# A change to a kernel

A Trainium2 kernel in Tile. Each change is traced through the code before it is run; then its result is given, and at the end why.

## The inputs

From the reference program:

~~~python
D_MODEL = 1024
BATCH = 1
SEQ = 1024
DEPTH = 1
N_HEADS = 8
N_KV_HEADS = 2
HEAD_DIM = 64
Q_WIDTH = N_HEADS * HEAD_DIM
KV_WIDTH = N_KV_HEADS * HEAD_DIM
ROPE_THETA = 500000.0
ROT_FRACTION = 4
IDX_HEADS = 8
IDX_DIM = 64
IDXQ_WIDTH = IDX_HEADS * IDX_DIM
TOPK_MAX = 256
Q_BLOCK = 128
CONV_DIM = 512
CONV_WIDTH = 3
N_BRANCHES = 2
IN_SPLIT_SIZES = (Q_WIDTH, KV_WIDTH, KV_WIDTH, IDXQ_WIDTH, IDX_DIM, IDX_HEADS,
                  CONV_DIM, CONV_DIM, CONV_DIM, N_BRANCHES * D_MODEL)
IN_WIDTH = Q_WIDTH + 2 * KV_WIDTH + IDXQ_WIDTH + IDX_DIM + IDX_HEADS + 3 * CONV_DIM + N_BRANCHES * D_MODEL
N_GROUPS = 4
EXPERTS_PER_GROUP = 8
N_EXPERTS = N_GROUPS * EXPERTS_PER_GROUP
EXPERT_TOPK = 2
D_EXPERT = 512
EXPERT_BLOCK = 128
LN_EPS = 1e-5
DEEPNORM_ALPHA = (2 * DEPTH) ** 0.25
DEEPNORM_BETA = (8 * DEPTH) ** -0.25
kernel_name = "hybrid_dsa_shortconv_hmoe_block"
_drawn_inputs = setup_inputs
def setup_inputs(seed: int = 0) -> dict:
    key = jax.random.key(seed)
    ks = jax.random.split(key, 20)
    nrm = jax.random.normal
    L = DEPTH
    v_lo = Q_WIDTH + KV_WIDTH
    v_hi = v_lo + KV_WIDTH
    w_in = nrm(ks[1], (L, D_MODEL, IN_WIDTH), jnp.float32) * D_MODEL ** -0.5
    w_in = w_in.at[:, :, v_lo:v_hi].multiply(DEEPNORM_BETA)
    return {
        "x": nrm(ks[0], (BATCH, SEQ, D_MODEL), jnp.float32),
        "w_in": w_in,
        "gate_bias": 0.01 * nrm(ks[2], (L, N_BRANCHES * D_MODEL), jnp.float32),
        "w_attn_up": nrm(ks[3], (L, Q_WIDTH, D_MODEL), jnp.float32) * Q_WIDTH ** -0.5 * DEEPNORM_BETA,
        "w_conv_up": nrm(ks[4], (L, CONV_DIM, D_MODEL), jnp.float32) * CONV_DIM ** -0.5 * DEEPNORM_BETA,
        "conv_w": nrm(ks[5], (L, CONV_WIDTH, CONV_DIM), jnp.float32) * CONV_WIDTH ** -0.5,
        "w_out": nrm(ks[6], (L, D_MODEL, D_MODEL), jnp.float32) * D_MODEL ** -0.5 * DEEPNORM_BETA,
        "ln1_g": 1.0 + 0.02 * nrm(ks[7], (L, D_MODEL), jnp.float32),
        "ln1_b": 0.02 * nrm(ks[8], (L, D_MODEL), jnp.float32),
        "router_group_w": nrm(ks[9], (L, D_MODEL, N_GROUPS), jnp.float32) * D_MODEL ** -0.5,
        "router_group_b": 0.01 * nrm(ks[10], (L, N_GROUPS), jnp.float32),
        "router_expert_w": nrm(ks[11], (L, N_GROUPS, D_MODEL, EXPERTS_PER_GROUP), jnp.float32) * D_MODEL ** -0.5,
        "router_expert_b": 0.01 * nrm(ks[12], (L, N_GROUPS, EXPERTS_PER_GROUP), jnp.float32),
        "w_gate_e": nrm(ks[13], (L, N_EXPERTS, D_MODEL, D_EXPERT), jnp.float32) * D_MODEL ** -0.5,
        "w_up_e": nrm(ks[14], (L, N_EXPERTS, D_MODEL, D_EXPERT), jnp.float32) * D_MODEL ** -0.5,
        "w_down_e": nrm(ks[15], (L, N_EXPERTS, D_EXPERT, D_MODEL), jnp.float32) * D_EXPERT ** -0.5 * DEEPNORM_BETA,
        "ln2_g": 1.0 + 0.02 * nrm(ks[16], (L, D_MODEL), jnp.float32),
        "ln2_b": 0.02 * nrm(ks[17], (L, D_MODEL), jnp.float32),
    }
def setup_inputs(seed=0):
    import zlib
    import numpy as np
    out = dict(_drawn_inputs(seed))
    spreads = {}
    factors = {'gate_bias': 41.528,
     'w_attn_up': 3.267,
     'router_group_b': 8.0,
     'router_expert_b': 21.19,
     'ln2_g': 8.152,
     'ln2_b': 8.206}
    for name, (base, spread) in spreads.items():
        noise = np.random.default_rng([zlib.crc32(name.encode()), seed]).standard_normal(out[name].shape)
        drawn = base * np.exp(spread * noise) if base else spread * noise
        out[name] = __import__('jax').numpy.asarray(drawn.astype(out[name].dtype))
    for name, factor in factors.items():
        out[name] = (out[name] * factor).astype(out[name].dtype)
    return out
~~~

## The kernel

This version passes the check below. Parts that the changes do not touch are left out, as marked.

~~~python
import math
from contextlib import ExitStack, contextmanager
import numpy as np
import concourse.bass as bass
import concourse.tile as tile
from concourse import mybir
F32 = mybir.dt.float32
F32R = mybir.dt.float32r
I16 = mybir.dt.int16
U16 = mybir.dt.uint16
I32 = mybir.dt.int32
AF = mybir.ActivationFunctionType
OP = mybir.AluOpType
AX = mybir.AxisListType
P = 128
S = 1024
D = 1024
KT = D // P
NB = S // P
NH = 8
HD = 64
NE = 32
DE = 512
TOPK = 256
LN_EPS = 1e-5
ALPHA = 2.0 ** 0.25
NEG = -1.0e30
NOVF = 15
QUOTA = {"w": 5, "c": 8, "a": 3, "g": 3}
LATE = 20000
AHEAD = 2
BATCH = 6
SPARE = (5, 6, 11, 16, 21, 26)
SPAGES = 8
PREFETCH = 6
FINE = 10
ORDER = (2, 3, 6, 7, 0, 1, 4, 5)
EARLY_OUT = 5
OUT_STEP = 2
SIG = 2
ATH = 1
OHB = 8
LO0 = 2
ATAG = "c"
OUT_AT = 3
NT = 3
LAST = 4
DVE_NORM = (7,)
POOL_NORM = ()
FAST = ()
FINISH = {8: (5, 7), 9: (6,), 10: ()}
YTAG = {29: "aa", 30: "ac", 31: "cw"}
MINFILL = 400.
MINFILL0 = 800.
FILLEND = 32
ET = mybir.EngineType
class PageList:
    def __init__(self, pages):
        self.pages = pages
    def __getitem__(self, key):
        return self.pages[key[1] // 2][:, key[1] % 2]
def build(tc, I, out):
    nc = tc.nc
    es = ExitStack()
    PSUM = bass.MemoryType.PSUM
    const = es.enter_context(tc.tile_pool(name="const", bufs=1))
    dram = es.enter_context(tc.tile_pool(name="dram", bufs=1, space=bass.MemoryType.DRAM))
    ot_d = dram.tile([P, 4, S], F32, name="ot_d")
    qn_d = dram.tile([S, 512], F32, name="qn_d")
    ga_d = dram.tile([8, P, S], F32, name="ga_d")
    gc_d = dram.tile([8, P, S], F32, name="gc_d")
    h1_d = dram.tile([S, D], F32, name="h1_d")
    y_d = dram.tile([S, D], F32, name="y_d")
    def iota(shape, pattern, base, mult, name, pool=None):
        t = (pool or const).tile(shape, F32, name=name)
        nc.gpsimd.iota(t, pattern=pattern, base=base, channel_multiplier=mult,
                       allow_small_or_imprecise_dtypes=True)
        return t
    diff = iota([P, P], [[1, P]], 0, -1, "diff")
    ident = const.tile([P, P], F32, name="ident")
    nc.vector.tensor_scalar(ident, diff, 0.0, None, op0=OP.is_equal)
    identr = const.tile([P, P], F32R, name="identr")
    nc.vector.tensor_copy(identr, ident)
    bias01 = const.tile([P, 2 * P], F32, name="bias01")
    nc.vector.memset(bias01, 0.0)
    nc.vector.tensor_scalar(bias01[:, P:], diff, 0.0, NEG, op0=OP.is_gt, op1=OP.mult)
    wis = const.tile([P, NB, 8], F32, name="wis")
    big = es.enter_context(tc.tile_pool(name="big", bufs=4))
    pg = es.enter_context(tc.tile_pool(name="pg", bufs=1))
    def page(name, shape=(P, 1024), dt=F32, tag="w"):
        return pg.tile(list(shape), dt, name=name, tag=tag, bufs=QUOTA[tag])
    def prio(offset):
        @contextmanager
        def g():
            tc.cur_priority += offset
            yield
            tc.cur_priority -= offset
        return g()
    def chunk(name, shape, dt=F32R):
        return big.tile(list(shape), dt, name=name, tag="er")
    def part(name, shape, tag, bufs, dt=F32, pool=None):
        return (pool or kv).tile(list(shape), dt, name=name, tag=tag, bufs=bufs)
    exps = {}
    def split(src, hi, lo, hi_eng="act", lo_eng="dve"):
        if hi_eng == "act":
            exps["last"] = nc.scalar.activation(hi, src, AF.Copy).ins
        else:
            nc.vector.tensor_copy(hi, src)
        eng = nc.vector if lo_eng == "dve" else nc.gpsimd
        eng.tensor_tensor(lo, src, hi.bitcast(F32), op=OP.subtract)
    def load_split(src, r, h, l, lo_eng="dve"):
        nc.sync.dma_start(r, src)
        split(r, h, l, lo_eng=lo_eng)
    def mm3(ps, sh, sl, mh, ml, start, stop):
        nc.tensor.matmul(ps, sh, mh, start=start, stop=False)
        nc.tensor.matmul(ps, sh, ml, start=False, stop=False)
        return nc.tensor.matmul(ps, sl, mh, start=False, stop=stop).ins
    dp = ExitStack()
    ps = dp.enter_context(tc.tile_pool(name="ps", bufs=2, space=PSUM))
    def psf(name, shape=(P, 512), tag="f", dt=F32):
        return ps.tile(list(shape), dt, name=name, tag=tag, bufs={"f": 2, "l": 3, "tr": 2, "pv": 1}[tag])
    d0 = ExitStack()
    kv = d0.enter_context(tc.tile_pool(name="kv", bufs=1))
    def load_pair(name, i, cols, tag, w, rtag="w"):
        r = page("wr", [P, 2, cols], tag=rtag)
        h = page("wh", [P, 2, cols], F32R, tag)
        l = page("wl", [P, 2, cols], F32R, tag)
        load_split(I[name][:, 2 * i:2 * i + 2], r, h, l)
        w[0].extend((h[:, 0], h[:, 1]))
        w[1].extend((l[:, 0], l[:, 1]))
# ... lines 131 to 143 left out
    cosb = const.tile([P, NB, 16], F32, name="cosb")
    nc.sync.dma_start(cosb, I["rope"][0])
    sinb = const.tile([P, NB, 16], F32, name="sinb")
    nc.sync.dma_start(sinb, I["rope"][1])
    gbias = const.tile([P, 16], F32, name="gbias")
    nc.sync.dma_start(gbias, I["gate_bias"])
    cw = const.tile([P, 4, 3], F32, name="cw")
    nc.sync.dma_start(cw, I["conv_w"])
    kT = kv.tile([P, 3, S], F32R, name="kT")
    kiT = [page("kiT", dt=F32R, tag="g") for _ in range(2)]
    vhl = kv.tile([P, NB, 2, P], F32R, name="vhl")
    def load_nat(name, cols, tags):
        w = [], []
        for i in range(4):
            load_pair(name, i, cols, tags[i], w, "wg"[i % 2])
        return w
    def proj_nat(w, cols, t):
        p = psf("pj")
        for k in range(KT):
            mm3(p[:, :cols], xh[k][:, t * P:(t + 1) * P], xl[k][:, t * P:(t + 1) * P], w[0][k], w[1][k],
                k == 0, k == KT - 1)
        return p
    def rope(n, t, heads):
        c = cosb[:, t, :][:, None, :].to_broadcast([P, heads, 16])
        s0 = sinb[:, t, 0:8][:, None, :].to_broadcast([P, heads, 8])
        s1 = sinb[:, t, 8:16][:, None, :].to_broadcast([P, heads, 8])
        a = kv.tile([P, 8, 16], F32, name="ropea", tag="ropea", bufs=1)
        b = kv.tile([P, 8, 16], F32, name="ropeb", tag="ropeb", bufs=1)
        a, b = a[:, :heads], b[:, :heads]
        nc.gpsimd.tensor_tensor(b[:, :, 0:8], n[:, :, 8:16], s0, op=OP.mult)
        nc.gpsimd.tensor_tensor(b[:, :, 8:16], n[:, :, 0:8], s1, op=OP.mult)
        nc.gpsimd.tensor_tensor(a, n[:, :, 0:16], c, op=OP.mult)
        nc.gpsimd.tensor_tensor(n[:, :, 0:16], a, b, op=OP.add)
    def stack(n, flip=0):
        st = page("st", [P, NH, 2, HD], F32R, "a")
        n3 = n.rearrange("p (h d) -> p h d", h=NH)
        for a, h0, h1 in ((0, 0, NH - flip), (1, NH - flip, NH)):
            if h1 > h0:
                nc.vector.tensor_copy(st[:, h0:h1, a], n3[:, h0:h1])
                nc.gpsimd.tensor_tensor(st[:, h0:h1, 1 - a], n3[:, h0:h1], st[:, h0:h1, a].bitcast(F32),
                                        op=OP.subtract)
        return st
    def stack_T(st, qT, half):
        tr = psf("tr", (P, 4, P), "tr", F32R)
        for h in range(4):
            nc.tensor.transpose(tr[:, h], st[:, 4 * half + h].rearrange("p a d -> p (a d)"), identr)
        nc.scalar.activation(qT[:, 4 * half:4 * half + 4], tr, AF.Copy)
# ... lines 191 to 204 left out
        st = page("kst", [P, 5, P], F32R, "a")
# ... lines 206 to 212 left out
        tr = psf("tr", (P, 4, P), "tr", F32R)
# ... lines 214 to 217 left out
        tr = psf("tr", (P, 4, P), "tr", F32R)
# ... lines 219 to 222 left out
    for t in range(2, NB):
# ... lines 224 to 227 left out
        st = stack(qn)
        qT = page("qiT", [P, NH, P], F32R, "a")
        for half in range(2):
            stack_T(st, qT, half)
        L = (t + 1) * P
        sc = kv.tile([P, L], F32, name=f"score{t}")
# ... lines 234 to 255 left out
    junk = kv.tile([P, S], U16, name="junk")
    keys = kv.tile([P, 18 * P], U16, name="keys")
    def topk(blocks):
        ng = len(blocks)
        V = nc.vector
        def tmp(name, dt=F32):
            return const.tile([P, ng], dt, name=f"{name}{blocks[0]}")
        cnt, acc, neg, sg, off, need = [tmp(n) for n in ("cnt", "acc", "neg", "sg", "off", "need")]
        hi, lo, msk = [tmp(n, I32) for n in ("thi", "tlo", "msk")]
        L = [(t + 1) * P for t in blocks]
        key = [keys[:, sum(L[:i]):sum(L[:i + 1])] for i in range(ng)]
        def count(op, dt, c, o):
            for i in range(ng):
                V.tensor_scalar(junk[:, :L[i]], key[i].bitcast(dt), c[:, i:i + 1], None, op0=op, op1=OP.add,
                                accum_out=o[:, i:i + 1])
        def descend(name, base, dt, above=None):
            c = tmp(name)
            V.memset(c, base + 32768.0)
            for bit in range(15, -1, -1):
                count(OP.is_ge, dt, c, cnt)
                if above is not None:
                    V.tensor_tensor(cnt, cnt, above, op=OP.add)
                step = float(1 << bit)
                V.tensor_scalar(acc, cnt, TOPK - 0.5, step, op0=OP.is_ge, op1=OP.mult)
                V.scalar_tensor_tensor(c, acc, -step / 2 if bit else -1.0, c, op0=OP.add, op1=OP.add)
            return c
# ... lines 282 to 287 left out
        above = tmp("above")
        count(OP.is_gt, I16, th, above)
        V.tensor_scalar(neg, th, 0.0, None, op0=OP.is_lt)
        V.tensor_scalar(sg, neg, -2.0, 1.0, op0=OP.mult, op1=OP.add)
        V.tensor_scalar(off, neg, 65535.0, None, op0=OP.mult)
# ... lines 293 to 299 left out
        V.tensor_scalar(msk, neg, 32767.0, None, op0=OP.mult)
        V.tensor_tensor(hi, hi, msk, op=OP.bitwise_xor)
        V.tensor_scalar(hi, hi, 16, None, op0=OP.logical_shift_left)
        V.tensor_tensor(tl, tl, sg, op=OP.mult)
        V.tensor_tensor(lo, tl, off, op=OP.add)
        V.tensor_tensor(hi, hi, lo, op=OP.bitwise_or)
        for i, t in enumerate(blocks):
            s = score[t]
            T = hi.bitcast(F32)[:, i:i + 1]
# ... lines 309 to 316 left out
    def load_col(j, rtag="a"):
        r = page("cr", [P, KT, P], tag=rtag)
        h = page("ch", [P, KT, P], F32R)
        l = page("cl", [P, KT, P], F32R)
        load_split(I["w_ct"][j], r, h, l, "pool")
        return h, l
    def proj_col(j, use):
        h, l = load_col(j)
        for n in range(2):
            c = slice(n * 512, n * 512 + 512)
            p = psf("pc")
            for k in range(KT):
                mm3(p, h[:, k], l[:, k], xh[k][:, c], xl[k][:, c], k == 0, k == KT - 1)
            use(p, c)
    def load_up(name, j, late=False):
        w = page("uw", [P, 2, 4, P], F32R)
        r = page("ur", [P, 4, P], tag="a") if late else part("ur", [P, 4, P], "u", 2)
        load_split(I[name][j], r, w[:, 0], w[:, 1], "pool")
        return w
    convh, convl = [], []
    conv_y = {}
    def conv_in(i):
        cc = page("cc", tag="g")
        proj_col(3 * i, lambda p, c: nc.scalar.activation(cc[:, c], p, AF.Copy))
        proj_col(3 * i + 1, lambda p, c: nc.vector.tensor_tensor(cc[:, c], p, cc[:, c], op=OP.mult))
        y = page("y", tag="g")
        nc.vector.tensor_scalar(y, cc, cw[:, i, 2:3], None, op0=OP.mult)
        nc.vector.scalar_tensor_tensor(y[:, 1:], cc[:, :S - 1], cw[:, i, 1:2], y[:, 1:], op0=OP.mult, op1=OP.add)
        nc.vector.scalar_tensor_tensor(y[:, 2:], cc[:, :S - 2], cw[:, i, 0:1], y[:, 2:], op0=OP.mult, op1=OP.add)
        conv_y[i] = y
    def conv_out(i):
        y = conv_y[i]
        h = page("convh", dt=F32R, tag="c")
        l = page("convl", dt=F32R, tag="c")
        def gated(p, c):
            nc.vector.tensor_tensor(y[:, c], p, y[:, c], op=OP.mult)
            split(y[:, c], h[:, c], l[:, c], lo_eng="pool")
        proj_col(3 * i + 2, gated)
        convh.append(h)
        convl.append(l)
    def up_half(uw, xh, xl, n, p):
        for k in range(4):
            yield mm3(p, uw[:, 0, k], uw[:, 1, k], xh(k), xl(k), k == 0, k == 3)
    def gconv_tile(j):
        uw = load_up("w_cu", j)
        g = page("g", tag="g")
        proj_col(12 + j, lambda p, c: nc.scalar.activation(g[:, c], p, AF.Sigmoid, bias=gbias[:, 8 + j:9 + j],
                                                           scale=1.0))
        for n in range(2):
            c = slice(n * 512, n * 512 + 512)
            p = psf("pu")
            for _ in up_half(uw, lambda k: convh[k][:, c], lambda k: convl[k][:, c], n, p):
                pass
            nc.vector.tensor_tensor(g[:, c], p, g[:, c], op=OP.mult)
        nc.sync.dma_start(gc_d[j], g)
# ... lines 372 to 386 left out
    def load_att(i, c, h, l, tag):
        load_split(ot_d[:, 2 * i:2 * i + 2, c], page("ar", [P, 2, 512], tag=tag)[:, :, :c.stop - c.start], h, l)
    def merge(n):
        for _ in range(2):
            mt.append(chunk("mt", [P, 8, 2, 256]))
        ah, al = att[n]
        c = slice(n * 512, n * 512 + 512)
        for j in range(8):
            uw = load_up("w_au", j, n == 1)
            gg = page("gg", [P, 2, 512], tag="g")
            nc.sync.dma_start(gg[:, 0], ga_d[j][:, c])
            ggs.append(nc.sync.dma_start(gg[:, 1], gc_d[j][:, c]).ins)
            p = psf("pu")
            for k, m in enumerate(up_half(uw, lambda k: ah[:, k], lambda k: al[:, k], n, p)):
                if k == SIG:
                    with tc.issue_after(exps["ph"]), tc.issue_after(exps["exp"]):
                        nc.scalar.activation(gg[:, 0], gg[:, 0], AF.Sigmoid, bias=gbias[:, j:j + 1], scale=1.0)
                if k == 3:
                    nc.vector.tensor_tensor(gg[:, 0], p, gg[:, 0], op=OP.mult)
                    nc.vector.tensor_tensor(gg[:, 1], gg[:, 0], gg[:, 1], op=OP.add)
                    for q in range(2):
                        split(gg[:, 1, q * 256:(q + 1) * 256], mt[2 * n + q][:, j, 0], mt[2 * n + q][:, j, 1])
                yield
# ... lines 410 to 417 left out
    def att_query(b):
        qn = part("aqn", [P, 512], "ah", 2)
        nc.sync.dma_start(qn, qn_d[b * P:(b + 1) * P, :])
        st = stack(qn, 4)
        qTs[b] = page("qT", [P, NH, P], F32R, "a")
        for half in range(2):
            yield 512
            stack_T(st, qTs[b], half)
    probs = {}
    def att_probs(b, hp):
        L = (b + 1) * P
# ... lines 429 to 462 left out
        def products(k0, n):
            ph, pl = halves[k0]
            for i, w in enumerate((ph, pl)):
                for kk in range(n):
                    k = k0 + kk
                    nc.tensor.matmul(o, vhl[:, k, g], w[:, kk].rearrange("p a q -> p (a q)"), start=k + i == 0,
                                     stop=k == b and i == 1)
# ... lines 470 to 502 left out
    for i in range(FILLEND):
        const_w = MINFILL if i >= 8 else MINFILL0
        if i < len(units):
            L = (units[i][0] + 1) * P
# ... lines 507 to 513 left out
    for _ in att_query(0):
        pass
    for i in range(len(units) + AHEAD):
# ... lines 517 to 527 left out
        while gens:
            for gn in list(gens):
                cost = next(gn, None)
                if cost is None:
                    gens.remove(gn)
                    continue
                if done == 1 and i >= len(units):
                    fill = merge(0)
                    done = 2
                if done == 2:
                    next(fill, None)
                    continue
                credit += ratio * (cost + (MINFILL if i >= 8 else MINFILL0))
                while credit > 0:
                    credit -= 1536
                    if next(fill, 0) == 0 and done == 0:
                        done = 1
                        a = chunk("att0", [P, 2, 4, 512])
# ... lines 546 to 549 left out
    ath = [page("ath", [P, 2, 512], F32R, "c") for _ in range(4)]
    with tc.issue_after(exps["ph"]):
        for i in range(2):
            split(ar[i][:, :, :384], ath[i][:, :, :384], ath[2 + i][:, :, :384])
# ... lines 554 to 556 left out
    for _ in fill:
        pass
    d0.close()
    ovr = es.enter_context(tc.tile_pool(name="ovr", bufs=1, side="right"))
    sp = es.enter_context(tc.tile_pool(name="sp", bufs=SPAGES, side="right"))
    dr = ExitStack()
    rt = dr.enter_context(tc.tile_pool(name="rt", bufs=1, side="right"))
    wr = rt.tile([P, KT, 36], F32, name="wr")
    nc.sync.dma_start(wr, I["w_router"])
    rb = rt.tile([P, 36], F32, name="rb")
    nc.sync.dma_start(rb, I["b_router"].to_broadcast([P, 36]))
    lgt = rt.tile([P, NB, 36], F32, name="lgt")
    ones = rt.tile([P, P], F32, name="ones")
    nc.vector.memset(ones, 1.0)
    woh, wol = {}, {}
    def spage(name, dt=F32):
        return sp.tile([P, 1024], dt, name=name, tag="p")
    def load_out(i):
        if i in (2, 3, 6, 7):
            h, l = spage("woh", F32R), spage("wol", F32R)
        else:
            h = page("woh", dt=F32R, tag="w" if i in (4, 5) else "c")
            l = page("wol", dt=F32R, tag="w" if i in (4, 5) else "c")
        load_split(I["w_out"][:, i], page("wor", tag="c"), h, l)
        woh[i], wol[i] = h, l
    def norm_params(pool, i):
        g = pool("lng")
        nc.sync.dma_start(g, I["ln"][2 * i:2 * i + 1].to_broadcast([P, D]))
        b = pool("lnb")
        nc.sync.dma_start(b, I["ln"][2 * i + 1:2 * i + 2].to_broadcast([P, D]))
        return g, b
    def layer_norm(s, st, g, b, o, sq):
        nc.vector.tensor_scalar(st[:, 1:2], st[:, 0:1], -1.0 / D, None, op0=OP.mult)
        nc.scalar.activation(sq, s, AF.Square, bias=st[:, 1:2], scale=1.0, accum_out=st[:, 2:3])
        nc.vector.tensor_scalar(st[:, 3:4], st[:, 2:3], 1.0 / D, LN_EPS, op0=OP.mult, op1=OP.add)
        nc.scalar.activation(st[:, 4:5], st[:, 3:4], AF.Sqrt)
        nc.vector.reciprocal(st[:, 5:6], st[:, 4:5])
        nc.vector.scalar_tensor_tensor(o, s, st[:, 1:2], g, op0=OP.add, op1=OP.mult)
        for c in (slice(0, D // 2), slice(D // 2, D)):
            nc.vector.scalar_tensor_tensor(o[:, c], o[:, c], st[:, 5:6], b[:, c], op0=OP.mult, op1=OP.add)
    for i, _ in enumerate(merge(1)):
        if i % 4 == OUT_STEP and 0 <= i // 4 - OUT_AT < EARLY_OUT:
            with tc.issue_after(ggs[-1]):
                load_out(ORDER[i // 4 - OUT_AT])
    for i in ORDER[EARLY_OUT:]:
        load_out(i)
    g1, b1 = norm_params(lambda n: page(n, tag="c"), 0)
    raw0 = [page("er", tag=t) for t in "wcc"] + [rt.tile([P, 1024], F32, name="er")]
    for j, r in enumerate(raw0):
        nc.sync.dma_start(r, I["w_e"][0][:, 1024 * j:1024 * (j + 1)])
    iota32 = iota([P, NE], [[1, NE]], 0, 0, "iota32")
    iota128 = iota([P, P], [[1, P]], 0, 0, "iota128")
    tokm = iota([P, NB], [[P, NB]], -2 * S, 1, "tokm")
    pcol = iota([P, 1], [[0, 1]], 0, 1, "pcol")
    upper = rt.tile([P, P], F32, name="upper")
    nc.vector.tensor_scalar(upper, diff, 0.0, None, op0=OP.is_gt)
    V = nc.vector
    gates = const.tile([P, 2, NB], F32, name="gates")
    M = [ovr.tile([P, NB, NE], F32, name=f"M{k}") for k in range(2)]
    R = [rt.tile([P, NB, 2, NE], F32, name=f"R{k}") for k in range(2)]
    msum = rt.tile([P, NB, NE], F32, name="msum")
    mpre = rt.tile([P, NB + 1, NE], F32, name="mpre")
    pos = ovr.tile([P, 2, NB], F32, name="pos")
    V.memset(mpre[:, 0], 0.0)
    early = rt.tile([P, 2 * NE], F32, name="early")
    def choose(b0, b1, inline):
        n = b1 - b0
        bs = slice(b0, b1)
        def small(name, shape):
            return rt.tile([P] + list(shape), F32, name=f"{name}{b0}")
        def first_max(vals, m, name):
            mxv = small(name + "m", [n])
            V.tensor_reduce(mxv, vals, axis=AX.X, op=OP.max)
            eq = small(name + "q", [n, m])
            V.tensor_tensor(eq, vals, mxv[:, :, None].to_broadcast([P, n, m]), op=OP.is_equal)
            V.scalar_tensor_tensor(eq, eq, -64.0, iota32[:, :m][:, None, :].to_broadcast([P, n, m]), op0=OP.mult,
                                   op1=OP.add)
            ix = small(name + "i", [n])
            V.tensor_reduce(ix, eq, axis=AX.X, op=OP.min)
            return mxv, ix
        def onehot(o, ix, m, base):
            V.scalar_tensor_tensor(o, ix[:, :, None].to_broadcast([P, n, m]), base,
                                   iota32[:, :m][:, None, :].to_broadcast([P, n, m]), op0=OP.add, op1=OP.is_equal)
            return o
# ... lines 641 to 651 left out
        v1, i1 = first_max(sel, 8, "r1")
        def odds():
            ge = small("ge", [n, 4])
            V.tensor_tensor(ge, gl, gmax[:, :, None].to_broadcast([P, n, 4]), op=OP.subtract)
            V.tensor_tensor(v1, v1, v0, op=OP.subtract)
            nc.scalar.activation(ge, ge, AF.Exp)
            nc.scalar.activation(v1, v1, AF.Exp)
            return ge
        if inline:
            ge = odds()
        for k, ix in enumerate((i0, i1)):
            V.scalar_tensor_tensor(ix, grp, 8.0, ix, op0=OP.mult, op1=OP.add)
            onehot(M[k][:, bs], ix, NE, 64.0 * 9)
        V.tensor_tensor(msum[:, bs], M[0][:, bs], M[1][:, bs], op=OP.add)
        w = n * NE
        for t in range(b0, b1):
            V.tensor_tensor(mpre[:, t + 1], mpre[:, t], msum[:, t], op=OP.add)
        def weights(ge):
            pgrp = small("pgrp", [n])
            V.tensor_reduce(pgrp, ge, axis=AX.X, op=OP.add)
            V.tensor_scalar(v0, v1, 1.0, None, op0=OP.add)
            V.tensor_tensor(v0, v0, pgrp, op=OP.mult)
            V.reciprocal(gates[:, 0, bs], v0)
            V.tensor_tensor(gates[:, 1, bs], gates[:, 0, bs], v1, op=OP.mult)
            for k in range(2):
                nc.gpsimd.tensor_tensor(R[k][:, bs, 1], M[k][:, bs],
                                        gates[:, k, bs][:, :, None].to_broadcast([P, n, NE]), op=OP.mult)
        def places():
            pp = psf("pj")
            nc.tensor.matmul(pp[:, :w], upper, msum[:, bs].rearrange("p t e -> p (t e)"), start=True, stop=False)
            nc.tensor.matmul(pp[:, :w], ones, mpre[:, bs].rearrange("p t e -> p (t e)"), start=False, stop=True)
            for k in range(2):
                nc.gpsimd.tensor_tensor(R[k][:, bs, 0], M[k][:, bs],
                                        tokm[:, bs][:, :, None].to_broadcast([P, n, NE]), op=OP.mult)
            if inline:
                weights(ge)
            tmp = small("tmp", [2, n, NE])
            for k in range(2):
                V.tensor_tensor(tmp[:, k], M[k][:, bs], pp[:, :w].rearrange("p (t e) -> p t e", t=n), op=OP.mult)
            V.tensor_reduce(pos[:, :, bs], tmp, axis=AX.X, op=OP.add)
            ohs = {}
            for t in range(b0, b1):
                for k in range(2):
                    ohs[t, k] = rt.tile([P, P], F32, name="oh", tag="oh", bufs=OHB)
                    V.tensor_scalar(ohs[t, k], iota128, pos[:, k, t:t + 1], None, op0=OP.is_equal)
            return ohs
        def collect(p, ohs):
            for i, (t, k) in enumerate(ohs):
                nc.tensor.matmul(p[:, 0:2 * NE], ohs[t, k], R[k][:, t].rearrange("p a e -> p (a e)"),
                                 start=i == 0, stop=i == len(ohs) - 1)
        return places, odds, weights, collect
    xns, h1s, mixed = {}, {}, {}
    def mix_step(t, n, k):
        cs, c = slice(t % 2 * P, t % 2 * P + P), slice(n * 512, n * 512 + 512)
        mm3(mixed[t, n], mt[t // 2][:, k, 0, cs], mt[t // 2][:, k, 1, cs], woh[k][:, c], wol[k][:, c],
            k == ORDER[0], k == ORDER[-1])
    def mix(t, between):
        xn = xns[t] = page("xn", tag="g")
        nc.sync.dma_start(xn, I["x"][t * P:(t + 1) * P, :])
        st = part("lnst", [P, 8], "lnst", 2, pool=pg)
        if t == 0:
            for n in range(2):
                for u in range(2):
                    mixed[u, n] = psf("mix", tag="f" if u and n else "l")
            for k in ORDER:
                for u in range(2):
                    for n in range(2):
                        mix_step(u, n, k)
        for n in range(2):
            c = slice(n * 512, n * 512 + 512)
            if t > 1:
                mixed[t, n] = psf("mix", tag="l")
                for k in ORDER:
                    mix_step(t, n, k)
            V.scalar_tensor_tensor(xn[:, c], xn[:, c], ALPHA, mixed.pop((t, n)), op0=OP.mult, op1=OP.add,
                                   accum_out=st[:, 6 + n:7 + n])
            if n == 0:
                between()
        V.tensor_tensor(st[:, 0:1], st[:, 6:7], st[:, 7:8], op=OP.add)
        h1 = h1s[t] = page("h1", tag="a")
        layer_norm(xn, st, g1, b1, h1, h1)
        nc.sync.dma_start(h1_d[t * P:(t + 1) * P, :], h1)
    hTs = {}
    def turn(t):
        h1, xn = h1s.pop(t), xns.pop(t)
        nc.scalar.activation(xn, h1, AF.Copy, scale=ALPHA)
        nc.sync.dma_start(y_d[t * P:(t + 1) * P, :], xn)
        hT = hTs[t] = page("h1T", [P, KT, P], tag="a")
        for half in range(2):
            tr = psf("tr", (P, 4, P), "tr")
            for k in range(4):
                kk = 4 * half + k
                nc.tensor.transpose(tr[:, k], h1[:, kk * P:(kk + 1) * P], ident)
            exps["turn"] = nc.scalar.activation(hT[:, 4 * half:4 * half + 4], tr, AF.Copy).ins
    def logits(t):
        hT = hTs.pop(t)
        p = psf("pj")
        for k in range(KT):
            nc.tensor.matmul(p[:, :36], hT[:, k], wr[:, k], start=k == 0, stop=k == KT - 1)
        V.tensor_tensor(lgt[:, t], p[:, :36], rb, op=OP.add)
    gidx = const.tile([P, NE], I32, name="gidx")
    gate = const.tile([P, NE], F32, name="gate")
    for t in range(NB):
        mix(t, lambda: turn(max(0, t - 1 - (t == 2))) if t > 1 else None)
        for u in range(0 if t == 2 else t - 1, t) if t > 1 else ():
            if u == 1 and t == 2:
                turn(1)
            logits(u)
        if t == BATCH:
            places, odds, weights, collect = choose(0, BATCH, False)
    ohs = places()
    weights(odds())
    turn(NB - 1)
    logits(NB - 1)
    pe = psf("pe", tag="pv")
    collect(pe, ohs)
    V.tensor_scalar(early[:, 0:NE], pe[:, 0:NE], 2.0 * S, None, op0=OP.add)
    V.tensor_copy(early[:, NE:2 * NE], pe[:, NE:2 * NE])
    tensor_order.close()
    d2 = ExitStack()
    def mpage(name, shape=(P, 1024), dt=F32, tag="m", bufs=5):
        return mg.tile(list(shape), dt, name=name, tag=tag, bufs=bufs)
    xg = {}
    def token_rows(i):
        xg[i] = page("xg", tag="a")
        nc.gpsimd.memset(xg[i], 0.0)
    raw, parts, xT, gu, act, hT = {}, {}, {}, {}, {}, {}
    def w_load(i, e, c, load):
        if i in SPARE:
            raw[e, c] = [spage("er") for _ in range(4)]
            for j, r in enumerate(raw[e, c]):
                load(r, c, j)
        else:
            r = big.tile([P, 4, 1024], F32, name="er", tag="er")
            raw[e, c] = [r[:, j] for j in range(4)]
            if i < len(chunks) - FINE:
                load(r, c)
            else:
                for j in range(4):
                    load(r[:, j], c, j)
    lo_tags = []
    def lo_page(j):
        if not lo_tags:
            lo_tags.extend("wwwgwwgg")
        return page("el", dt=F32R, tag=lo_tags.pop(0))
    def split_hi(e, c):
        parts[e, c] = [page("eh", dt=F32R, tag="c") for _ in range(4)], []
        for j, h in enumerate(parts[e, c][0]):
            nc.scalar.activation(h, raw[e, c][j], AF.Copy)
    def split_lo(e, c, engines):
        hi, lo = parts[e, c]
        r = raw[e, c]
        for eng in engines:
            j = len(lo)
            lo.append(lo_page(j))
            eng.tensor_tensor(lo[j], r[j], hi[j].bitcast(F32), op=OP.subtract)
        if len(lo) == 4:
            raw.pop((e, c))
    def w_split(e, c, pool=True):
        r = raw.pop((e, c))
        hi, lo = parts[e, c] = [], []
        for j in range(4):
            hi.append(page("eh", dt=F32R, tag="c"))
            lo.append(lo_page(j))
            split(r[j], hi[j], lo[j], lo_eng="pool" if pool and j == 3 else "dve")
    def gather(e, gi):
        nc.gpsimd.indirect_dma_start(out=xg[e % 3], out_offset=None, in_=h1_d,
                                     in_offset=bass.IndirectOffsetOnAxis(ap=gi, axis=0),
                                     bounds_check=S - 1, oob_is_err=False)
    def tokens_T(e):
        xT[e] = [mpage(n, [P, KT, P], F32R, "m", 5) for n in ("exh", "exl")]
        for half in range(2):
            tr = ps2.tile([P, 4, P], F32, name="etr", tag="etr")
            for k in range(4):
                kk = 4 * half + k
                nc.tensor.transpose(tr[:, k], xg[e % 3][:, kk * P:(kk + 1) * P], ident)
            split(tr, xT[e][0][:, 4 * half:4 * half + 4], xT[e][1][:, 4 * half:4 * half + 4])
    def gate_up(e, c, half):
        if half == 0:
            gu[e, c] = ps2.tile([P, DE], F32, name=f"gu{c}", tag=f"gu{c}")
        hi, lo = parts[e, c]
        for k in range(4 * half, 4 * half + 4):
            cs = slice((k % 2) * DE, (k % 2 + 1) * DE)
            mm3(gu[e, c], xT[e][0][:, k], xT[e][1][:, k], hi[k // 2][:, cs], lo[k // 2][:, cs], k == 0, k == KT - 1)
        if half == 0:
            return
        p = gu.pop((e, c))
# ... lines 839 to 841 left out
        V.tensor_tensor(act[e], p, act[e], op=OP.mult)
    def hidden_T(e):
        hT[e] = mpage("hT", [P, 2, 4, P], F32R, "m", 5)
        tr = ps2.tile([P, 4, P], F32, name="etr", tag="etr")
        for k in range(4):
            nc.tensor.transpose(tr[:, k], act[e][:, k * P:(k + 1) * P], ident)
        split(tr, hT[e][:, 0], hT[e][:, 1])
    def down(e, gt, between=None):
        py = ps2.tile([P, D], F32, name="py", tag="py", bufs=1)
        hi, lo = parts[e, 2]
        for k in range(4):
            for n in range(2):
                cs = slice(n * 512, n * 512 + 512)
                mm3(py[:, cs], hT[e][:, 0, k], hT[e][:, 1, k], hi[k][:, cs], lo[k][:, cs], k == 0, k == 3)
            if k == 1 and between is not None:
                between()
        yo = spage("yo")
        if e == NE - 1:
            keep(e, py, gt)
        nc.scalar.activation(yo, py, AF.Copy, scale=gt)
        return yo
    def scatter(yo, si):
        nc.gpsimd.indirect_dma_start(out=y_d, out_offset=bass.IndirectOffsetOnAxis(ap=si, axis=0),
                                     in_=yo, in_offset=None, bounds_check=S - 1, oob_is_err=False, compute_op=OP.add)
    late = {}
    def keep(e, yo, gt=None):
        oh = spage("loh", F32R)
        yh, yl = (page("yh", [P, 2, 512], F32R, t) for t in YTAG[e])
        V.tensor_scalar(oh, iota_s, gidxf[:, e:e + 1], None, op0=OP.is_equal)
        for n in range(2):
            c = slice(n * 512, n * 512 + 512)
            if gt is None:
                split(yo[:, c], yh[:, n], yl[:, n])
            else:
                nc.scalar.activation(yh[:, n], yo[:, c], AF.Copy, scale=gt)
                V.scalar_tensor_tensor(yl[:, n], yo[:, c], gt, yh[:, n].bitcast(F32), op0=OP.mult, op1=OP.subtract)
        late[e] = oh, yh, yl
    def load_expert(e):
        def load(r, c, j=None):
            w = I["w_e"][e][:, 4096 * c:4096 * (c + 1)].rearrange("p (j n) -> p j n", j=4)
            nc.sync.dma_start(r, w if j is None else w[:, j])
        return load
    chunks = [(0, 0)]
    for e in range(NE - 1):
        chunks += [(e, 1), (e + 1, 0), (e, 2)]
    chunks[-1:] = [(NE - 1, 1), (NE - 2, 2), (NE - 1, 2)]
    def next_load(i):
        if i < len(chunks):
            w_load(i, *chunks[i], load_expert(chunks[i][0]))
    raw[chunks[0]] = raw0
    for i in range(1, PREFETCH):
        next_load(i)
    with tc.manual_schedule(engines={ET.PE, ET.DVE, ET.Activation, ET.Pool}):
        with tc.issue_after(exps["turn"]):
            split_hi(*chunks[0])
            split_hi(*chunks[1])
        G = nc.gpsimd
        split_lo(*chunks[0], [V, V, G, G])
        token_rows(0)
        token_rows(1)
        places, odds, weights, collect = choose(BATCH, NB, True)
        ohs = places()
        pi = psf("pi", tag="l")
        collect(pi, ohs)
        split_lo(*chunks[1], [V, G])
        V.tensor_tensor(gidx, pi[:, 0:NE], early[:, 0:NE], op=OP.add)
        V.tensor_tensor(gate, pi[:, NE:2 * NE], early[:, NE:2 * NE], op=OP.add)
        token_rows(2)
        for e in range(3):
            gather(e, gidx[:, e:e + 1])
        pc = psf("pj")
        nc.tensor.matmul(pc[:, :NE], ones, mpre[:, NB], start=True, stop=True)
        cnts = ovr.tile([P, NE], F32, name="cnts")
        V.tensor_copy(cnts, pc[:, :NE])
        dr.close()
        mg = d2.enter_context(tc.tile_pool(name="mg", bufs=1, side="right"))
        ovp = d2.enter_context(tc.tile_pool(name="ovp", bufs=1, side="right"))
        dp.close()
        ps2 = d2.enter_context(tc.tile_pool(name="ps2", bufs=2, space=PSUM))
        split_lo(*chunks[1], [V, V])
        tokens_T(0)
    tensor_order = ExitStack()
    tensor_order.enter_context(tc.manual_schedule(engines={ET.PE}))
    if True:
        for i, (e, c) in enumerate(chunks):
            next_load(i + PREFETCH)
            if i + 2 < len(chunks):
                w_split(*chunks[i + 2], i + 2 < len(chunks) - LAST)
            if c == 2:
                yo = down(e, gate[:, e:e + 1], (lambda: hidden_T(NE - 1)) if e == NE - 2 else None)
                if e < NE - NT:
                    scatter(yo, gidx[:, e:e + 1])
                else:
                    if e < NE - 1:
                        keep(e, yo)
                    late[e] += yo,
                continue
            gate_up(e, c, 0)
            if c == 0 and e > 0:
                hidden_T(e - 1)
            if c == 1:
                if e == NE - NT - 1:
                    iota_s = spage("iota_s")
                    nc.gpsimd.iota(iota_s, pattern=[[1, S]], base=0, channel_multiplier=0,
                                   allow_small_or_imprecise_dtypes=True)
                    gidxf = const.tile([P, NE], F32, name="gidxf")
# ... lines 948 to 954 left out
    warm = const.tile([P, 1], F32, name="warm")
    def second_norm(rows):
        yr = [big.tile([P, 4, 1024], F32, name="yr", tag="er") for _ in range(2)]
        ys = [yr[t // 4][:, t % 4] for t in range(NB)]
        sts = [mg.tile([P, 8], F32, name="lnst", tag="lnst", bufs=NB) for t in range(NB)]
        ps_, done = {}, {}
        for t, y in enumerate(ys):
            nc.sync.dma_start(y, y_d[t * P:(t + 1) * P, :])
        def products(t, lo, hi):
            for n in range(2):
                if lo == 0:
                    ps_[t, n] = ps2.tile([P, DE], F32, name=f"gu{n}", tag=f"gu{n}")
                for i in range(lo, hi):
                    oh, yh, yl, _ = rows[i]
                    for w in (yh, yl):
                        nc.tensor.matmul(ps_[t, n], oh[:, t * P:(t + 1) * P], w[:, n], start=i == 0 and w is yh,
                                         stop=i == len(rows) - 1 and w is yl)
        def add(t, n):
            y, c = ys[t], slice(n * 512, n * 512 + 512)
            V.scalar_tensor_tensor(y[:, c], ps_[t, n], 1.0, y[:, c], op0=OP.mult, op1=OP.add,
                                   accum_out=sts[t][:, 6 + n:7 + n])
        def square(t):
            y, st, sq = ys[t], sts[t], page("sq", tag="c")
            if rows:
                V.tensor_scalar(st[:, 1:2], st[:, 6:7], st[:, 7:8], -1.0 / D, op0=OP.add, op1=OP.mult)
            else:
                nc.scalar.activation(sq, y, AF.Copy, accum_out=st[:, 0:1])
                V.tensor_scalar(st[:, 1:2], st[:, 0:1], -1.0 / D, None, op0=OP.mult)
            nc.scalar.activation(sq, y, AF.Square, bias=st[:, 1:2], scale=1.0, accum_out=st[:, 2:3])
        def root(t):
            st = sts[t]
            V.tensor_scalar(st[:, 3:4], st[:, 2:3], 1.0 / D, LN_EPS, op0=OP.mult, op1=OP.add)
            nc.scalar.activation(st[:, 4:5], st[:, 3:4], AF.Sqrt)
        def scale(t):
            y, st = ys[t], sts[t]
            V.reciprocal(st[:, 5:6], st[:, 4:5])
            if t not in DVE_NORM:
                V.tensor_tensor(st[:, 1:2], st[:, 1:2], st[:, 5:6], op=OP.mult)
                nc.scalar.activation(y, y, AF.Identity, bias=st[:, 1:2], scale=st[:, 5:6])
                if t not in FAST:
                    nc.gpsimd.tensor_tensor(y, y, g2, op=OP.mult)
                if t in POOL_NORM:
                    nc.gpsimd.tensor_tensor(y, y, b2, op=OP.add)
        def finish(t):
            y, st = ys[t], sts[t]
            if t in DVE_NORM:
                V.scalar_tensor_tensor(y, y, st[:, 1:2], g2, op0=OP.add, op1=OP.mult)
                V.scalar_tensor_tensor(y, y, st[:, 5:6], b2, op0=OP.mult, op1=OP.add)
            elif t not in POOL_NORM:
                if t in FAST:
                    V.tensor_tensor(y, y, g2, op=OP.mult)
                V.tensor_tensor(y, y, b2, op=OP.add)
            nc.sync.dma_start(out[t * P:(t + 1) * P, :], y)
# ... lines 1008 to 1028 left out
    nbx = ovr.tile([P, NE], F32, name="nbx")
    nbi = ovr.tile([P, NE], I32, name="nbi")
    V.tensor_scalar(nbi, cnts, 127.0, None, op0=OP.add)
    V.tensor_scalar(nbi, nbi, 7, None, op0=OP.arith_shift_right)
    V.tensor_scalar(nbx, nbi, -1.0, 0.0, op0=OP.add, op1=OP.max)
    oend = const.tile([P, NE], F32, name="oend")
    V.tensor_tensor_scan(oend, nbx, nbx, 0.0, op0=OP.add, op1=OP.bypass)
    obase = ovr.tile([P, NE], F32, name="obase")
    V.tensor_tensor(obase, oend, nbx, op=OP.subtract)
    ovs = const.tile([P, 2, NB], F32, name="ovs")
    ovm = ovr.tile([P, 2, NB], F32, name="ovm")
    for k in range(2):
        tmp = ovr.tile([P, NB, NE], F32, name="tmpo", tag="tmpo")
        V.tensor_tensor(tmp, M[k], obase[:, None, :].to_broadcast([P, NB, NE]), op=OP.mult)
        V.tensor_reduce(ovs[:, k], tmp, axis=AX.X, op=OP.add)
    V.scalar_tensor_tensor(ovs, ovs, 128.0, pos, op0=OP.mult, op1=OP.add)
    V.tensor_scalar(ovm, pos, 128.0, None, op0=OP.is_ge)
    V.scalar_tensor_tensor(ovs, ovs, -127.0, ovm, op0=OP.add, op1=OP.mult)
    V.tensor_scalar(ovs, ovs, -1.0, None, op0=OP.add)
    nov = const.tile([P, 1], I32, name="nov")
    V.tensor_copy(nov, oend[:, NE - 1:NE])
    it = const.tile([P, 1], F32, name="it")
    V.memset(it, 0.0)
    dg = const.tile([P, 2, NB, 2], F32, name="dg")
# ... lines 1053 to 1057 left out
    with tc.For_i(0, n_over, 1):
        ov = ovp.tile([P, 2 * NB], F32, name="ov", tag="ov")
        sc_ = ovp.tile([P, 4], F32, name="osc", tag="osc")
        V.tensor_scalar(sc_[:, 0:1], it, -128.0, None, op0=OP.mult)
        V.tensor_scalar(ov, ovs.rearrange("p k t -> p (k t)"), sc_[:, 0:1], None, op0=OP.add)
        po = ps2.tile([P, DE], F32, name="gu0", tag="gu0")
        for i in range(2 * NB):
            oh = ovp.tile([P, P], F32, name="oh2", tag="oh2", bufs=2)
# ... lines 1066 to 1068 left out
        oi = ovp.tile([P, 8], I32, name="oi", tag="oi")
        og = ovp.tile([P, 4], F32, name="og", tag="og")
        V.tensor_scalar(oi[:, 0:1], po[:, 0:1], 2.0 * S, None, op0=OP.add)
        V.tensor_copy(og[:, 0:1], po[:, 1:2])
        em = ovp.tile([P, NE], F32, name="em", tag="em")
        V.tensor_scalar(em, oend, it, None, op0=OP.is_le, op1=OP.add, accum_out=sc_[:, 1:2])
# ... lines 1075 to 1077 left out
        def load(r, c):
            nc.gpsimd.indirect_dma_start(out=r.rearrange("p j n -> p (j n)"), out_offset=None, in_=w_rows,
                                         in_offset=bass.IndirectOffsetOnAxis(ap=oi[:, 1 + c:2 + c], axis=0),
                                         bounds_check=NE * P * 3 - 1, oob_is_err=False)
# ... lines 1082 to 1098 left out
        V.tensor_scalar(it, it, 1.0, None, op0=OP.add)
# ... lines 1100 to 1105 left out
    def tiled(m):
        return c(m.reshape(-1, P, m.shape[1]).transpose(1, 0, 2))
# ... lines 1108 to 1130 left out
    ge = a["w_gate_e"][0].reshape(NE, KT, P, DE).transpose(0, 2, 1, 3).reshape(NE, P, -1)
# ... lines 1132 to 1134 left out
    half = 8
# ... lines 1136 to 1141 left out
def kernel(**inputs):
    import concourse.bacc as _bacc
    from concourse.bass_utils import run_bass_kernel_spmd as _run
    arrays = pack(inputs)
    nc = _bacc.Bacc("TRN2", target_bir_lowering=False, num_devices=1)
    I = {n: nc.dram_tensor(f"in_{n}", a.shape, mybir.dt.from_np(a.dtype), kind="ExternalInput").ap()
         for n, a in arrays.items()}
    out = nc.dram_tensor("out_h", (S, D), F32, kind="ExternalOutput").ap()
    with tile.TileContext(nc, schedule_with_timeline_sim=True) as tc:
        build(tc, I, out)
    r = _run(nc, [{f"in_{n}": a for n, a in arrays.items()}], core_ids=[0])
    return r.results[0]["out_h"].reshape(1, S, D)
~~~

## The check

Each version is built for the chip and then run in the instruction-level simulator with its race detector on. The run must end, and the outputs must be finite and agree with the reference within bounds. A version can fail by a data race, a semaphore race, a deadlock, NaN or inf, wrong values, a read of memory that it has not written, or a refusal by the build. The simulator fills memory that was never written with NaN and refuses most reads of bytes that still belong to an earlier tile. Tile gives a tile its slot at its first write; tiles of one tag take their slots in the order in which the code first writes them, while other ready work may be reordered; a deadlock over slots is found when the kernel is built.

## Change 1, to the kernel above

~~~diff
--- before.py
+++ after.py
@@ -39,6 +39,7 @@
 OUT_STEP = 2
 SIG = 2
 ATH = 1
+H1 = 1
 OHB = 8
 LO0 = 2
 ATAG = "c"
@@ -589,7 +590,7 @@
         nc.vector.tensor_scalar(st[:, 1:2], st[:, 0:1], -1.0 / D, None, op0=OP.mult)
         nc.scalar.activation(sq, s, AF.Square, bias=st[:, 1:2], scale=1.0, accum_out=st[:, 2:3])
         nc.vector.tensor_scalar(st[:, 3:4], st[:, 2:3], 1.0 / D, LN_EPS, op0=OP.mult, op1=OP.add)
-        nc.scalar.activation(st[:, 4:5], st[:, 3:4], AF.Sqrt)
+        exps["sqrt"] = nc.scalar.activation(st[:, 4:5], st[:, 3:4], AF.Sqrt).ins
         nc.vector.reciprocal(st[:, 5:6], st[:, 4:5])
         nc.vector.scalar_tensor_tensor(o, s, st[:, 1:2], g, op0=OP.add, op1=OP.mult)
         for c in (slice(0, D // 2), slice(D // 2, D)):
@@ -734,8 +735,6 @@
     hTs = {}
     def turn(t):
         h1, xn = h1s.pop(t), xns.pop(t)
-        nc.scalar.activation(xn, h1, AF.Copy, scale=ALPHA)
-        nc.sync.dma_start(y_d[t * P:(t + 1) * P, :], xn)
         hT = hTs[t] = page("h1T", [P, KT, P], tag="a")
         for half in range(2):
             tr = psf("tr", (P, 4, P), "tr")
@@ -743,6 +742,8 @@
                 kk = 4 * half + k
                 nc.tensor.transpose(tr[:, k], h1[:, kk * P:(kk + 1) * P], ident)
             exps["turn"] = nc.scalar.activation(hT[:, 4 * half:4 * half + 4], tr, AF.Copy).ins
+        nc.scalar.activation(xn, h1, AF.Copy, scale=ALPHA)
+        nc.sync.dma_start(y_d[t * P:(t + 1) * P, :], xn)
     def logits(t):
         hT = hTs.pop(t)
         p = psf("pj")
@@ -794,10 +795,12 @@
         if not lo_tags:
             lo_tags.extend("wwwgwwgg")
         return page("el", dt=F32R, tag=lo_tags.pop(0))
-    def split_hi(e, c):
-        parts[e, c] = [page("eh", dt=F32R, tag="c") for _ in range(4)], []
-        for j, h in enumerate(parts[e, c][0]):
-            nc.scalar.activation(h, raw[e, c][j], AF.Copy)
+    def split_hi(e, c, j0, j1):
+        if j0 == 0:
+            parts[e, c] = [], []
+        for j in range(j0, j1):
+            parts[e, c][0].append(page("eh", dt=F32R, tag="c"))
+            nc.scalar.activation(parts[e, c][0][j], raw[e, c][j], AF.Copy)
     def split_lo(e, c, engines):
         hi, lo = parts[e, c]
         r = raw[e, c]
@@ -892,18 +895,21 @@
     for i in range(1, PREFETCH):
         next_load(i)
     with tc.manual_schedule(engines={ET.PE, ET.DVE, ET.Activation, ET.Pool}):
+        G = nc.gpsimd
+        EA, EB, EC = [G] * 4, (0, [V, G]), [V, V]
+        with tc.issue_after(exps["sqrt"]):
+            split_hi(*chunks[1], 0, H1)
         with tc.issue_after(exps["turn"]):
-            split_hi(*chunks[0])
-            split_hi(*chunks[1])
-        G = nc.gpsimd
-        split_lo(*chunks[0], [V, V, G, G])
+            split_hi(*chunks[1], H1, 4)
+            split_hi(*chunks[0], 0, 4)
+        split_lo(*chunks[1], EA)
         token_rows(0)
         token_rows(1)
         places, odds, weights, collect = choose(BATCH, NB, True)
         ohs = places()
         pi = psf("pi", tag="l")
         collect(pi, ohs)
-        split_lo(*chunks[1], [V, G])
+        split_lo(*chunks[EB[0]], EB[1])
         V.tensor_tensor(gidx, pi[:, 0:NE], early[:, 0:NE], op=OP.add)
         V.tensor_tensor(gate, pi[:, NE:2 * NE], early[:, NE:2 * NE], op=OP.add)
         token_rows(2)
@@ -918,7 +924,8 @@
         ovp = d2.enter_context(tc.tile_pool(name="ovp", bufs=1, side="right"))
         dp.close()
         ps2 = d2.enter_context(tc.tile_pool(name="ps2", bufs=2, space=PSUM))
-        split_lo(*chunks[1], [V, V])
+        if EC:
+            split_lo(*chunks[0], EC)
         tokens_T(0)
     tensor_order = ExitStack()
     tensor_order.enter_context(tc.manual_schedule(engines={ET.PE}))
~~~

### Trace

1. Hunks, in order.
 - `H1 = 1`: a new constant.
 - `layer_norm`: records the Sqrt instruction as `exps["sqrt"]`. No buffer changes.
 - `turn`: the ALPHA copy into `xn` and its DMA to `y_d` move after the transposes. Touches `xn` (tag "g"), `h1` (tag "a"), `y_d`.
 - `split_hi`: gains a range `j0, j1` and allocates each `eh` page (tag "c") one at a time.
 - Manual block: the hi parts of `chunks[1]` come first (page 0 after `sqrt`, pages 1 to 3 after `turn`), then all four of `chunks[0]`. The lo parts become `chunks[1]` on Pool four times, then two of `chunks[0]` on `[V, G]` after `collect`, then two on `[V, V]` after `dp.close()`. Touches tag "c" (eh), tags "w" and "g" (el), `raw0` (tags "w", "c", "c", and `rt`).

2. `exps["sqrt"]`: is the name set before use? `mix(t, ...)` calls `layer_norm` for t = 0..7, all before the manual block, so the key holds the Sqrt of t = 7. In `second_norm` the Sqrt is written separately and does not touch it. The edge points backward in the code, which is sound.

3. `turn`: does moving the copy break a dependence? `xn` was last read by `layer_norm` as `s`. The copy overwrites it from `h1`, and the DMA then reads it. The `hT` transposes read only `h1`. `h1s.pop` and `xns.pop` hand over Python references only. `exps["turn"]` still names the last transpose copy, so pages 1 to 3 of `chunks[1]` need only that instruction. Tile tracks these accesses, and nothing before the manual block reads `y_d`. No fault here.

4. `split_hi` operands: with j0 = 0, `parts[e, c] = [], []`. The call (0, 1) appends page 0 and the call (1, 4) appends pages 1 to 3, with `parts[e, c][0][j]` indexed just after its append. For `chunks[0]`, (0, 4) gives four. The lo lists reach length 4 after EA for `chunks[1]`, and after EB plus EC (2 + 2) for `chunks[0]`. `raw` is popped only then. Pool subtracting SBUF from SBUF is legal. The Python bookkeeping closes.

5. Tag "c" slots, `QUOTA["c"] = 8`. Which pages hold them on entry to the manual block?
 - `load_out`: i in (2, 3, 6, 7) uses `spage`, i in (4, 5) uses tag "w", so only i = 0 and 1 use "c": `woh[0]`, `wol[0]`, `woh[1]`, `wol[1]`, four pages. The `wor` pages are temporaries.
 - `norm_params(lambda n: page(n, tag="c"), 0)`: g1 and b1, two pages.
 - `raw0 = [page("er", tag=t) for t in "wcc"] + [rt.tile(...)]`: `raw0[1]` and `raw0[2]`, two pages.
 That makes 8 of 8. The first four are freed by the matmuls of mix 7, g1 and b1 by `layer_norm` of t = 7. So six slots come free without touching `raw0`. The other two come free only after the last reader of `raw0[1]` and of `raw0[2]`.

6. The eight `eh` pages in the new order.
 - `chunks[1]` pages 0 to 3: four of the six free slots.
 - `chunks[0]` page 0 and page 1: the remaining two.
 - `chunks[0]` page 2: no free slot. It needs the release of `raw0[1]` or `raw0[2]`.
 Readers of `raw0[1]`: the hi copy of j = 1 (done) and the lo subtract of j = 1. Readers of `raw0[2]`: the hi copy of j = 2, which is the very instruction that needs the slot, and the lo subtract of j = 2 in EC, which reads `hi[2]`, its output. So only the lo subtract of j = 1 can release a slot for page 2.

7. Where is that subtract? `split_lo(*chunks[EB[0]], EB[1])` with `EB = (0, [V, G])`: j = 0 on DVE, j = 1 on Pool. It stands in the code after `choose(BATCH, NB, True)`, `places()` and `collect`. Before the change the same subtract stood in `split_lo(*chunks[0], [V, V, G, G])`, ahead of `choose`, and needed only hi pages 0 and 1 of `chunks[0]`, so it could run while ScalarE stood at its seventh `eh` page.

8. Does anything ahead of that Pool subtract need ScalarE work that lies behind the blocked page? `choose(..., inline=True)` calls `odds()`, which issues `nc.scalar.activation(ge, ge, AF.Exp)` and the Exp of `v1`. In the code these come after all of `split_hi(*chunks[0], 0, 4)`. The block is `tc.manual_schedule(engines={ET.PE, ET.DVE, ET.Activation, ET.Pool})`, by which these engines take the written order. The Exps therefore stand behind hi page 2 on ScalarE. ScalarE's queue is strict FIFO as the Trainium skill's TensorE page has it, so nothing at run time lets them pass either.

9. The Pool side: `places()` with inline calls `weights(ge)`, whose `V.tensor_reduce(pgrp, ge, ...)` reads the Exp result. `V.reciprocal` and `gates` follow, and then `nc.gpsimd.tensor_tensor(R[k][:, bs, 1], M[k][:, bs], gates...)` on Pool. These Pool multiplies precede the EB subtract of j = 1 in Pool's written order. DVE likewise reaches the EB subtract of j = 0 only after `pgrp`. The left-out part of `choose` (lines 641 to 651) does not hold these calls; `odds` and `weights` are printed.

10. The circle, link by link: hi page 2 of `chunks[0]` (ScalarE) waits for the slot of `raw0[1]`; that slot waits for the lo subtract of j = 1 (Pool); that waits on Pool for the R multiplies; those wait for `gates` (DVE), which wait for `pgrp`, which waits for the Exp of `ge` (ScalarE); that stands behind hi page 2. Could a seventh slot appear elsewhere? Earlier "c" users (`convh`, `convl`, `ath`, `wor` among them) have already given their slots to the eight named pages, and the quota is a fixed 8. Could the page order differ? Tiles of one tag are first written in code order, so page 2 is the seventh `eh` on every schedule. The circle does not open.

11. Remaining places. Tag "w" (5): `raw0[0]` plus four pages of woh/wol for i = 4 and 5. The lo tags run "wwwg" for `chunks[1]` and "wwgg" for `chunks[0]`; the fifth "w" page needs `raw0[0]` freed by the lo of j = 0, its predecessor, so this tag alone would move. Tag "g" has three slots, freed as the `xn` pages finish. `raw0[3]` lives in `rt`, and `dr.close()` now precedes its readers in EC (j = 3), while `mg` and `ovp` open in the same space on the right. Tile's release follows all accessors of a tile, so a later tile there would have to wait for the EC subtract. The first `mg` write in `tokens_T(0)` comes after EC in the code, so this adds no earlier fault.

12. Weighing: the wait circle over tag "c" is certain on the written order and is met when the slots are assigned, before any simulation. Nothing else in the diff yields wrong data. The forecast is that the build should find a deadlock over the slots, with hi page 2 of `chunks[0]` and the Exps of `odds()` each held by the other.

Verdict before the run: it deadlocks (chance of passing: 6 in 100).

### Result

The version deadlocked.

~~~text
DeadlockException: Deadlock detected!
Tile eh_7649 (needed by I-7650, InstActivation from kernel.py::803) is waiting for a slot of tag 'c' of pool 'pg' (bufs=8); all of that tag's slots are held by eh_7637, eh_7639, eh_7641, eh_7643, eh_7645, eh_7647, er_6759, er_6760.
Tile er_7907 (needed by I-7908, InstDMACopy from kernel.py::885) is waiting for a slot of tag 'er' (without tag= or offset=, a tile's tag is its name) of pool 'big' (bufs=4); all of that tag's slots are held by er_7621, er_7623, er_7625, er_7844.
If the tiles on a line above must be live at the same time, raise bufs= for their tag or give some of them another tag.
  line 1157, in kernel: with tile.TileContext(nc, schedule_with_timeline_sim=True) as tc:
~~~

## Trying a fix

Step 10 found it: eh_7649 is hi page 2 of `chunks[0]`; eh_7637 to eh_7647 are the six earlier hi pages, er_6759 and er_6760 are `raw0[1]` and `raw0[2]`. The repair writes hi pages 2 and 3 behind both Exps and EB, and reads `raw0[3]` before `dr.close()`.

~~~diff
--- before.py
+++ after.py
@@ -902,5 +902,5 @@
         with tc.issue_after(exps["turn"]):
             split_hi(*chunks[1], H1, 4)
-            split_hi(*chunks[0], 0, 4)
+            split_hi(*chunks[0], 0, 2)
         split_lo(*chunks[1], EA)
         token_rows(0)
@@ -911,4 +911,5 @@
         collect(pi, ohs)
         split_lo(*chunks[EB[0]], EB[1])
+        split_hi(*chunks[0], 2, 4)
         V.tensor_tensor(gidx, pi[:, 0:NE], early[:, 0:NE], op=OP.add)
         V.tensor_tensor(gate, pi[:, NE:2 * NE], early[:, NE:2 * NE], op=OP.add)
@@ -920,4 +921,6 @@
         cnts = ovr.tile([P, NE], F32, name="cnts")
         V.tensor_copy(cnts, pc[:, :NE])
+        if EC:
+            split_lo(*chunks[0], EC)
         dr.close()
         mg = d2.enter_context(tc.tile_pool(name="mg", bufs=1, side="right"))
@@ -925,6 +928,4 @@
         dp.close()
         ps2 = d2.enter_context(tc.tile_pool(name="ps2", bufs=2, space=PSUM))
-        if EC:
-            split_lo(*chunks[0], EC)
         tokens_T(0)
     tensor_order = ExitStack()
~~~

Six hi pages fit before the Exps. EB's subtract of j = 1 then frees `raw0[1]` for page 2; EC's first subtract frees `raw0[2]` for page 3, with no ScalarE work between. Lo pages need five "w" and three "g" slots, exactly the quotas. The EC move keeps DVE's order and only places the `raw0[3]` reads inside the life of `rt`. A second slot circle in the expert loop or a left-out line remains the risk, judged small. Chance of passing: 85 in 100.

The patched version passed the check.

The pass confirms that the slot circle is open; the patched version was not run on a chip. The patch cures the fault for the check, keeping `chunks[1]` first and its lo parts on Pool. It gives up having hi pages 2 and 3 of `chunks[0]` on ScalarE ahead of the Exps. Moving the EC subtracts before `dr.close()` was not tested alone, so the run does not show that it was needed.

## Why change 1 failed

The deciding rule is the code's: a fixed `QUOTA["c"]` together with the written order under `manual_schedule`. A page beyond the free slots may stand ahead of the Exps only if neither the subtract that frees its slot nor anything ahead of that subtract on its engine needs the Exps or other ScalarE work behind the page. Before the change all four subtracts of `chunks[0]` stood ahead of `choose`, so both raw pages under tag "c" could be released without the Exps.

On a chip. The build stops while the instructions are being ordered, so no program exists and nothing reaches a chip.

The trace in hindsight. Steps 5 to 10 decided it and hold: the slots were counted, the first page without one was named, and the circle was followed through `odds()`. The reading of `manual_schedule` as keeping the written order was taken from its name, and both results agree with it. Step 11's point, `raw0[3]` read after `dr.close()`, was never tested: the first build stopped before it could matter, and the patched version has those reads ahead of `dr.close()`.

To carry over. When a change reorders splits under a manual schedule, count the tag's slots page by page in the new order. For each page without a free slot, follow the instruction that frees one along its own engine, and see whether it or anything before it needs work queued behind that page.
